# A change to a kernel

A Trainium2 kernel in raw Bass. Each change is traced through the code before it is run; then its result is given, and at the end why.

## The inputs

From the reference program:

~~~python
D_MODEL = 1024
BATCH = 1
SEQ = 256
DEPTH = 2
N_MIXERS = 4
N_CONV = (DEPTH + 3) // N_MIXERS
N_SGU = (DEPTH + 2) // N_MIXERS
N_GDN = (DEPTH + 1) // N_MIXERS
N_MLA = DEPTH // N_MIXERS
N_DENSE = (DEPTH + 1) // 2
N_MOE = DEPTH // 2
DEEPNORM_ALPHA = (2 * DEPTH) ** 0.25
DEEPNORM_BETA = (8 * DEPTH) ** -0.25
CONV_WIDTH = 31
SGU_CHUNK = 128
SGU_GROUPS = 8
SGU_HALF = 2 * D_MODEL
GDN_HEADS = 8
GDN_DK = 128
GDN_DV = 128
GDN_CONV = 4
GDN_CHUNK = 64
GDN_QKV = 2 * GDN_HEADS * GDN_DK + GDN_HEADS * GDN_DV
GDN_PROJ = GDN_QKV + GDN_HEADS * GDN_DV + 2 * GDN_HEADS
MLA_HEADS = 8
MLA_Q_RANK = 512
MLA_KV_RANK = 256
MLA_NOPE = 128
MLA_ROPE = 64
MLA_V = 128
ROPE_THETA = 10000.0
Q_BLOCK = 128
FFN_HIDDEN = 7 * D_MODEL // 2
N_EXPERTS = 8
TOP_K = 2
MOE_BLOCK = 256
kernel_name = "hybrid_conv_sgu_gdn_mla_moe_deepnorm_adaln"
~~~

The reference program's inputs, by name, type and shape:

~~~text
x: float32 [1, 256, 1024]
c: float32 [1, 1024]
positions: int32 [1, 256]
ada_w: float32 [2, 1024, 6144]
ada_b: float32 [2, 6144]
ln_g: float32 [2, 2, 1024]
ln_b: float32 [2, 2, 1024]
conv_w_in: float32 [1, 1024, 2048]
conv_dw: float32 [1, 31, 1024]
conv_dw_b: float32 [1, 1024]
conv_ln_g: float32 [1, 1024]
conv_ln_b: float32 [1, 1024]
conv_w_out: float32 [1, 1024, 1024]
sgu_w_in: float32 [1, 1024, 4096]
sgu_b_in: float32 [1, 4096]
sgu_ln_g: float32 [1, 2048]
sgu_ln_b: float32 [1, 2048]
sgu_w_s: float32 [1, 8, 128, 128]
sgu_b_s: float32 [1, 8, 128]
sgu_w_out: float32 [1, 2048, 1024]
gdn_w_in: float32 [0, 1024, 4112]
gdn_conv: float32 [0, 4, 3072]
gdn_a_log: float32 [0, 8]
gdn_dt_bias: float32 [0, 8]
gdn_norm_g: float32 [0, 128]
gdn_w_out: float32 [0, 1024, 1024]
mla_w_in: float32 [0, 1024, 832]
mla_q_norm_g: float32 [0, 512]
mla_kv_norm_g: float32 [0, 256]
mla_w_uq: float32 [0, 512, 1536]
mla_w_ukv: float32 [0, 256, 2048]
mla_w_out: float32 [0, 1024, 1024]
ffn_w_in: float32 [1, 1024, 7168]
ffn_w_out: float32 [1, 3584, 1024]
moe_router: float32 [1, 1024, 8]
moe_w_in: float32 [1, 8, 1024, 7168]
moe_w_out: float32 [1, 8, 3584, 1024]
~~~

## The kernel

This version passes the check below. Parts that the changes do not touch are left out, as marked.

~~~python
from contextlib import ExitStack
import concourse.bass as bass
from concourse import mybir
ALU = mybir.AluOpType
ACT = mybir.ActivationFunctionType
F32 = mybir.dt.float32
F32R = mybir.dt.float32r
I32 = mybir.dt.int32
U32 = mybir.dt.uint32
P = 128
BANK = 512
SLOTS = 7
UNIT = 2048
HALF = UNIT // 2
def hybrid_trunk(nc, x, c, ada_w, ada_b, ln_g, ln_b, conv_w_in, conv_dw, conv_dw_b, conv_ln_g,
                 conv_ln_b, conv_w_out, sgu_w_in, sgu_b_in, sgu_ln_g, sgu_ln_b, sgu_w_s, sgu_b_s,
                 sgu_w_out, ffn_w_in, ffn_w_out, moe_router, moe_w_in, moe_w_out, out):
    _, S, D = x.shape
    NT = S // P
    KC = D // P
    F = ffn_w_out.shape[1]
    NJ = F // BANK
    FC = F // P
    E = moe_router.shape[2]
    TAPS = conv_dw.shape[1]
    PADL = TAPS - 1
    HS = sgu_w_out.shape[1]
    HC = HS // P
    G = sgu_w_s.shape[1]
    GW = HS // G
    DEPTH = ada_w.shape[0]
    ALPHA = (2 * DEPTH) ** 0.25
    SEG = 6
    ADB = SEG * D // BANK
    XS = 32
    CAP = P + XS
    NCOL = E + 4
    INU = 4 * NJ
    OUTU = FC // 2
    FFU = INU + OUTU
    DVE_CH = 5
    DIAGS = (KC - DVE_CH) * TAPS
    assert S <= 2 * CAP and E * CAP >= S and 4 * (CAP + 1) > 2 * S
    assert NT == 2 and KC == 8 and FC % 4 == 0 and FFU % SLOTS == 0 and SEG * D // P == 48
    def in_unit(w, col, kh):
        return w.rearrange("(k p) n -> p k n", p=P)[:, 4 * kh:4 * kh + 4, col:col + BANK]
    def out_unit(w, m):
        return w.rearrange("(k p) n -> p k n", p=P)[:, 2 * m:2 * m + 2, :]
    units, ada_at, split_at = [], [], []
    def add_ada(layer, b):
        for kh in range(2):
            ada_at.append(len(units))
            units.append(("ada", len(ada_at) - 1, in_unit(ada_w[layer], b * BANK, kh)))
    def add_split(ap):
        split_at.append(len(units))
        units.append(("split", len(split_at) - 1, ap))
# ... lines 57 to 64 left out
    CONV_OUT = len(split_at)
    for m in range(KC // 2):
        add_split(out_unit(conv_w_out[0], m))
    FFN = len(split_at)
# ... lines 69 to 75 left out
    SGU = len(split_at)
# ... lines 77 to 79 left out
    SGU_OUT = len(split_at)
    for m in range(HC // 2):
        add_split(out_unit(sgu_w_out[0], m))
    MOE = len(split_at)
    MOE_AT = len(units)
    assert MOE_AT % SLOTS == 0 and MOE % 2 == 0
    with ExitStack() as ctx:
        def sem(name):
            return ctx.enter_context(nc.semaphore(name))
        def sb(name, shape, dt=F32):
            return ctx.enter_context(nc.sbuf_tensor(name, shape, dt))
# ... lines 91 to 93 left out
        xs = sb("xs", [P, NT, D])
# ... lines 95 to 102 left out
        iota = sb("iota", [P, P])
# ... lines 104 to 118 left out
        ps = ctx.enter_context(nc.psum_tensor("ps", [P, 8, BANK], F32))
        ARENA = 80
        sb("arena", [P, ARENA * 256])
        base = nc.sbuf_base - ARENA * 1024
        def at(kib, name, shape, dt=F32):
            return nc.alloc_sbuf_tensor_at(name, shape, dt, offset=int(base + kib * 1024))
# ... lines 125 to 148 left out
        hid_lo = at(52, "hid_lo", [P, FC, S], F32R)
        vv = at(24, "vv", [P, NT, HS])
        uu = at(40, "uu", [P, NT, HS])
        s_lng = at(56, "s_lng", [P, HS])
        s_lnb = at(64, "s_lnb", [P, HS])
        brow = at(72, "brow", [P, 2, BANK])
        uT_hi = at(0, "uT_hi", [P, HC, S], F32R)
        uT_lo = at(56, "uT_lo", [P, HC, S], F32R)
        acc = at(0, "acc", [P, NT, D])
        oneh = at(8, "oneh", [P, NT, P])
        ggate = at(9, "ggate", [P, NT, P])
        ggT = at(10, "ggT", [P, 2 * NT, P])
        xe32 = at(24, "xe32", [P, KC, P])
        xe_hi = at(28, "xe_hi", [P, KC, P], F32R)
        xe_lo = at(32, "xe_lo", [P, KC, P], F32R)
        eh_hi = at(36, "eh_hi", [P, FC, P], F32R)
        eh_lo = at(50, "eh_lo", [P, FC, P], F32R)
        ye = at(64, "ye", [P, D])
        e_sil = at(68, "e_sil", [P, 1, BANK])
        e_hid = at(70, "e_hid", [P, 1, BANK])
        hidx_T = at(16, "hidx_T", [P, FC, XS])
        xx = at(20, "xx", [P, KC, XS])
        ggx = at(21, "ggx", [P, NT, P])
        yex = at(72, "yex", [P, D])
        silx = at(76, "silx", [P, P])
        hidx = at(76.5, "hidx", [P, P])
        onehx = at(77, "onehx", [P, NT, XS])
        iotax = at(77.5, "iotax", [P, P])
        small_at = [12 * 1024]
        def small(name, cols, dt=F32):
            t = nc.alloc_sbuf_tensor_at(name, [P, *cols], dt, offset=base + small_at[0])
            n = 4
            for d in cols:
                n *= d
            small_at[0] += (n + 31) // 32 * 32
            assert small_at[0] <= 16 * 1024
            return t
# ... lines 186 to 199 left out
        before = small("before", [E])
# ... lines 201 to 204 left out
        XF = 8
        meta = small("meta", [XF + 1 + NCOL])
        metai = small("metai", [XF + 1 + NCOL], I32)
        landed = [sem(f"landed{i}") for i in range(SLOTS)]
        x_landed, vec_landed, misc_landed = sem("x_landed"), sem("vec_landed"), sem("misc_landed")
        rows_landed, gb_landed = sem("rows_landed"), sem("gb_landed")
        sln_landed = sem("sln_landed")
        brow_landed = [sem("brow_landed0"), sem("brow_landed1")]
        stored = sem("stored")
        consts, pool_step, ws_masked = sem("consts"), sem("pool_step"), sem("ws_masked")
        hi_ready, lo_ready, half_used = sem("hi_ready"), sem("lo_ready"), sem("half_used")
        ada_used, ada_copied, ada_sums, ada_out = sem("ada_used"), sem("ada_copied"), sem("ada_sums"), sem("ada_out")
        vec_ps, vec_out, ws_ps, ws_out = sem("vec_ps"), sem("vec_out"), sem("ws_ps"), sem("ws_out")
        csil_ready, modb_ready, iota_ready = sem("csil_ready"), sem("modb_ready"), sem("iota_ready")
        pad_zero = sem("pad_zero")
        xT_ps, h32_out, h_ready = sem("xT_ps"), sem("h32_out"), sem("h_ready")
        sig_out, glu_out, diag_ready, diag_used = sem("sig_out"), sem("glu_out"), sem("diag_ready"), sem("diag_used")
        taps_out, dconv_out = sem("taps_out"), sem("dconv_out")
        mean_ps, centred, squared, var_ps, cvar, cdev, normed, cact, y_ready = (
# ... lines 224 to 231 left out
        logit_ps, mdif, mgate, mask_ready, rank_ps, meta_ready = (
            sem(n) for n in ("logit_ps", "mdif", "mgate", "mask_ready", "rank_ps", "meta_ready"))
        pick_ready, picked_ps, xe32_out, xe_ready = (
            sem(n) for n in ("pick_ready", "picked_ps", "xe32_out", "xe_ready"))
        ggT_ps, ggT_out, ye_ready, spread_ps, acc_out = (
            sem(n) for n in ("ggT_ps", "ggT_out", "ye_ready", "spread_ps", "acc_out"))
        dve_step, dve_turn, dve_last = sem("dve_step"), sem("dve_turn"), sem("dve_last")
        SB = ((6, 7), (4, 5))
        XB = (4, 2)
        YB = (6, 0)
        def flat(t):
            return t.rearrange("p a b -> p (a b)")
        def tok(t):
            return slice(t * P, (t + 1) * P)
        def wait_landed(eng, pos):
            eng.wait_ge(landed[pos % SLOTS], 16 * (pos // SLOTS + 1))
        block = ctx.enter_context(nc.Block())
        @block.sync
        def _(sp):
            for r0, n, vec in ((0, 48, ada_b[0]), (48, 48, ada_b[1]), (96, 8, c[0]), (104, 8, conv_dw_b[0]),
                               (112, 8, conv_ln_g[0]), (120, 8, conv_ln_b[0])):
                sp.dma_start(vecs[r0:r0 + n, :], vec.rearrange("(j p) -> j p", p=P)).then_inc(vec_landed, 16)
            sp.dma_start(vecs2[0:24, :], ln_g.rearrange("l n (j p) -> (l n j) p", p=P)[0:24, :]).then_inc(vec_landed, 16)
            sp.dma_start(vecs2[24:48, :], ln_b.rearrange("l n (j p) -> (l n j) p", p=P)[0:24, :]).then_inc(vec_landed, 16)
            for pos, (kind, n, src) in enumerate(units):
                if pos >= SLOTS:
                    k0, n0, _ = units[pos - SLOTS]
                    if k0 == "ada":
                        sp.wait_ge(ada_used, n0 + 1)
                    else:
                        sp.wait_ge(lo_ready, 2 * n0 + 2)
                dst = ring[:, pos % SLOTS, :].rearrange("p (k n) -> p k n", k=src.shape[1])
                sp.dma_start(dst, src).then_inc(landed[pos % SLOTS], 16)
                if pos == 1:
                    sp.dma_start(xs[:, :, :], x[0].rearrange("(t p) d -> p t d", p=P)).then_inc(x_landed, 16)
            w_in = moe_w_in[0].rearrange("e (k p) n -> e p k n", p=P)
            w_out = moe_w_out[0].rearrange("e (k p) n -> e p k n", p=P)
            def expert(e, i):
                for u in range(FFU):
                    sp.wait_ge(half_used, i * (2 * FFU) + (2 * (MOE + u - SLOTS) + 2))
                    if u < INU:
                        j, part, kh = u // 4, (u % 4) // 2, u % 2
                        src = w_in[bass.ds(e, 1), :, 4 * kh:4 * kh + 4, part * F + j * BANK:part * F + (j + 1) * BANK]
                    else:
                        src = w_out[bass.ds(e, 1), :, 2 * (u - INU):2 * (u - INU) + 2, :]
                    k = src.shape[2]
                    src = src.rearrange("e p k n -> (e p) k n")
                    dst = ring[:, u % SLOTS, :].rearrange("p (k n) -> p k n", k=k)
                    sp.dma_start(dst, src).then_inc(landed[u % SLOTS], 16)
            with sp.Fori(0, E) as i:
                expert(i, i)
            sp.wait_ge(meta_ready, 1)
            items = sp.value_load(metai[0:1, 4:5], min_val=E, max_val=NCOL - 1)
            with sp.If(items > E):
                with sp.Fori(E, items) as i:
                    e = sp.value_load(metai[0:1, bass.ds(i - E, 1)], min_val=0, max_val=E - 1)
                    expert(e, i)
                sp.nop()
            for t in range(NT):
                sp.wait_ge(x_ready, 2 * 3 + t + 1)
                sp.dma_start(out[0, tok(t), :], xs[:, t, :]).then_inc(stored, 16)
            sp.wait_ge(stored, 16 * NT)
        @block.gpsimd
        def _(pool):
            pool.memset(ident[:, :], 0.0).then_inc(pool_step, 1)
            pool.memset(ones[:, :], 1.0).then_inc(pool_step, 1)
            pool.memset(tri[:, :], 0.0).then_inc(pool_step, 1)
            pool.memset(sel4[:, :], 0.0).then_inc(pool_step, 1)
            pool.iota(iota_i[:, :], pattern=[[1, P]], base=0, channel_multiplier=0).then_inc(pool_step, 1)
            pool.wait_ge(pool_step, 5)
            pool.affine_select(out=ident[:, :], in_=ident[:, :], compare_op=ALU.not_equal, fill=1.0, base=0,
# ... lines 303 to 319 left out
            def norm_rows(q):
                pool.wait_ge(rows_used, q)
                pool.dma_start(lng[:, :], ln_g[q // 2, q % 2].partition_broadcast(P)).then_inc(rows_landed, 16)
                pool.dma_start(lnb[:, :], ln_b[q // 2, q % 2].partition_broadcast(P)).then_inc(rows_landed, 16)
# ... lines 324 to 337 left out
        def _(pe):
            def three(o, a_hi, a_lo, b_hi, b_lo, start, stop):
                nc.tensor.matmul(o, a_hi, b_hi, start=start, stop=False)
                nc.tensor.matmul(o, a_hi, b_lo, start=False, stop=False)
                return nc.tensor.matmul(o, a_lo, b_hi, start=False, stop=stop)
            def ada_rows(n, bank):
                if n:
                    pe.wait_ge(ada_copied, n)
                for kh in range(2):
                    pos = ada_at[2 * n + kh]
                    wait_landed(pe, pos)
                    for g in range(4):
                        mm = nc.tensor.matmul(ps[32 * g:32 * g + 32, bank, :], csil[:, 4 * kh + g, :],
                                              ring[:, pos % SLOTS, g * BANK:(g + 1) * BANK],
                                              start=(kh == 0), stop=(kh == 1), skip_group_check=True)
                    mm.then_inc(ada_used, 1)
            def ada_finish(n, bank):
                b = n % ADB
                pe.wait_ge(ada_copied, n + 1)
                if b // 2 in (2, 5):
                    mm = nc.tensor.matmul(ps[:, bank, :], sel4[:, :], modrow[:, :], start=True, stop=True)
                else:
                    for j in range(4):
                        mm = nc.tensor.matmul(ps[:, bank, 4 * b + j:4 * b + j + 1], modrow[:, tok(j)],
                                              sel4[:, 0:1], start=True, stop=True)
                mm.then_inc(ada_sums, 1)
            def turn_x(q, t):
                if q:
                    pe.wait_ge(x_ready, 2 * (q - 1) + t + 1)
                for k in range(KC):
                    mm = nc.tensor.transpose(ps[:, XB[t] + k // 4, (k % 4) * P:(k % 4 + 1) * P],
                                             xs[:, t, tok(k)], ident[:, :])
                mm.then_inc(xT_ps, 1)
            def out_unit_rows(h, hb, a_hi, a_lo, kc, nt, first, last, extra=None):
                pe.wait_ge(lo_ready, h + 1)
                for t in range(nt):
                    for dh in range(2):
                        mm = three(ps[:, YB[t] + dh, :], a_hi[:, kc, tok(t)], a_lo[:, kc, tok(t)],
                                   w_hi[:, hb, dh * BANK:(dh + 1) * BANK], w_lo[:, hb, dh * BANK:(dh + 1) * BANK],
                                   first, last)
                if extra is not None:
                    mm = extra_out(extra, hb % 2, kc)
                mm.then_inc(half_used, 1)
            def in_half_rows(hb, a_hi, a_lo, k0, t, bank):
                for kk in range(2):
                    k = k0 + kk
                    mm = three(ps[:, bank + t, :], a_hi[:, k, tok(t)], a_lo[:, k, tok(t)],
                               w_hi[:, hb, kk * BANK:(kk + 1) * BANK], w_lo[:, hb, kk * BANK:(kk + 1) * BANK],
                               k == 0, k == KC - 1)
                return mm
            def in_unit_rows(h, hb, a_hi, a_lo, k0, nt, bank, extra=None):
                pe.wait_ge(lo_ready, h + 1)
                for t in range(nt):
                    mm = in_half_rows(hb, a_hi, a_lo, k0, t, bank)
                if extra is not None:
                    mm = extra_in(extra, hb % 2, k0, bank + 1)
                mm.then_inc(half_used, 1)
            def first_block(h0, q):
                for t in range(NT):
                    pe.wait_ge(h_ready, 2 * q + t + 1)
                    for s in range(4):
                        if t == 0:
                            pe.wait_ge(lo_ready, h0 + s + 1)
                        if t == 0 and s == 1:
                            turn_x(q, 1)
                        mm = in_half_rows((h0 + s) % 4, hT_hi, hT_lo, 2 * s, t, 0)
                        if t:
                            mm.then_inc(half_used, 1)
# ... lines 406 to 419 left out
            def extra_in(slot, s, k0, bank):
                for kk in range(2):
                    for g in range(4):
                        w0 = s * HALF + kk * BANK + g * P
                        mm = nc.tensor.matmul(ps[32 * g:32 * g + 32, bank, 0:P], xx[:, k0 + kk, :],
                                              ring[:, slot, w0:w0 + P], start=(k0 + kk == 0),
                                              stop=(k0 + kk == KC - 1), skip_group_check=True)
                return mm
            def extra_out(slot, s, kc):
                for g in range(4):
                    w0 = s * HALF + g * (D // 4)
                    mm = nc.tensor.matmul(ps[32 * g:32 * g + 32, 1, 0:D // 4], hidx_T[:, kc, :],
                                          ring[:, slot, w0:w0 + D // 4], start=(kc == 0), stop=(kc == FC - 1),
                                          skip_group_check=True)
                return mm
            def swiglu(h0, c0, nt, a_hi, a_lo, hid, e_hi, e_lo, after, extra=False):
                for u in range(FFU):
                    j, b_part, kh = u // 4, (u % 4) // 2, u % 2
                    if nt == NT and u < 2:
                        if u == 0:
                            first_block(h0, 1)
                    elif nt == NT and u >= FFU - 2:
                        if u == FFU - 2:
                            last_rows(h0 + (2 * FFU - 4), e_hi, e_lo, FC)
                    elif u < INU:
                        if kh == 0:
                            pe.wait_ge(hid_out if b_part else silu_out, c0 + j)
                        for s in range(2):
                            in_unit_rows(h0 + (2 * u + s), (2 * u + s) % 4, a_hi, a_lo, 4 * kh + 2 * s, nt,
                                         2 * b_part, u % SLOTS if extra else None)
                    else:
                        for s in range(2):
                            kc = 2 * (u - INU) + s
                            if kc % 4 == 0:
                                pe.wait_ge(hidT_lo, c0 + (kc // 4 + 1))
                            if u == INU and s == 0:
                                pe.wait_ge(silu_out, c0 + NJ)
                            out_unit_rows(h0 + (2 * u + s), (2 * u + s) % 4, e_hi, e_lo, kc, nt,
                                          kc == 0, kc == FC - 1, u % SLOTS if extra else None)
                    if u % 4 == 1 and 5 <= u <= INU + 1:
                        j = (u - 5) // 4
                        pe.wait_ge(hid_out, c0 + (j + 1))
                        pe.wait_ge(hidT_lo, c0 + j)
                        for t in range(nt):
                            for f in range(4):
                                mm = nc.tensor.transpose(ps[:, 4 + t, f * P:(f + 1) * P], hid[:, t, tok(f)],
                                                         ident[:, :])
                        if nt == 1:
                            mm = nc.tensor.transpose(ps[:, 5, 0:P], hidx[:, :], ident[:, :])
                        mm.then_inc(hidT_ps, 1)
                    after(u)
# ... lines 471 to 498 left out
            for i in range(8):
                blk, part, kh = i // 4, (i % 4) // 2, i % 2
                if blk and kh == 0:
                    pe.wait_ge(glu_out if part else sig_out, 1)
                for s in range(2):
                    h = 2 * i + s
                    pe.wait_ge(lo_ready, h + 1)
                    for ch in range(4):
                        for kk in range(2):
                            k = 4 * kh + 2 * s + kk
                            w = slice(kk * BANK + ch * P, kk * BANK + (ch + 1) * P)
                            mm = three(ps[:, 4 * part + ch, 0:S], w_hi[:, h % 4, w], w_lo[:, h % 4, w],
                                       hT_hi[:, k, :], hT_lo[:, k, :], k == 0, k == KC - 1)
                    mm.then_inc(half_used, 1)
            pe.wait_ge(glu_out, 2)
            for n in range(4, ADB):
# ... lines 515 to 523 left out
            for n, ch in enumerate(order):
                if n in (0, 5):
                    pe.wait_ge(taps_out, 2 if n == 0 else 5)
                if n == 2:
                    pe.wait_ge(dconv_out, KC - DVE_CH)
# ... lines 529 to 543 left out
            def ada_between(u):
                if u < INU and u % 2 and u // 2 < ADB:
                    ada_rows(ADB + u // 2, 6)
                if u < INU and u % 2 == 0 and 1 <= u // 2 <= ADB:
                    n = ADB + u // 2 - 1
                    pe.wait_ge(ada_out, n)
                    ada_finish(n, 7)
                if u == INU - 1:
                    pe.wait_ge(ada_out, 2 * ADB)
# ... lines 553 to 570 left out
            for r in range(2 * NT * 2):
                t, m = r % 2, r // 2
                pe.wait_ge(gated, NT if r else NT)
                if r >= 4:
                    pe.wait_ge(uT_lo_out, r - 3)
# ... lines 576 to 596 left out
            nc.tensor.matmul(ps[:, 7, 0:E], tri[:, :], mask[:, 0, :], start=True, stop=True)
            nc.tensor.matmul(ps[:, 7, E:2 * E], ones[:, :], mask[:, 0, :], start=True, stop=False)
            nc.tensor.matmul(ps[:, 7, E:2 * E], tri[:, :], mask[:, 1, :], start=False, stop=True)
            nc.tensor.matmul(ps[:, 7, 2 * E:3 * E], ones[:, :], mask[:, 0, :], start=True, stop=False)
            nc.tensor.matmul(ps[:, 7, 2 * E:3 * E], ones[:, :], mask[:, 1, :], start=False, stop=True)\
                .then_inc(rank_ps, 1)
            def pick():
                for k in range(KC):
                    for t in range(NT):
                        nc.tensor.matmul(ps[:, 2 * (k // 4), (k % 4) * P:(k % 4 + 1) * P],
                                         xs[:, t, tok(k)], oneh[:, t, :], start=(t == 0), stop=(t == NT - 1))
                for k in range(KC):
                    for t in range(NT):
                        mm = nc.tensor.matmul(ps[:, 3, k * XS:(k + 1) * XS], xs[:, t, tok(k)], onehx[:, t, :],
                                              start=(t == 0), stop=(t == NT - 1))
                mm.then_inc(picked_ps, 1)
            def spread(extra):
                for t in range(NT):
                    for dh in range(2):
                        cols = slice(dh * BANK, (dh + 1) * BANK)
                        mm = nc.tensor.matmul(ps[:, SB[t][dh], :], ggT[:, t, :], ye[:, cols], start=True,
                                              stop=not extra)
                        if extra:
                            mm = nc.tensor.matmul(ps[:, SB[t][dh], :], ggT[:, NT + t, :], yex[:, cols],
                                                  start=False, stop=True)
                mm.then_inc(spread_ps, 1)
            def spread_last(flag):
                with pe.If(flag > 0):
                    spread(True)
                with pe.Else():
                    spread(False)
                pe.nop()
# ... lines 629 to 662 left out
        def _(act):
            def split(pos_slot, landed_count, h, hb, first):
                if first:
                    act.wait_ge(landed[pos_slot], landed_count)
                return nc.scalar.activation(w_hi[:, hb, :], ring[:, pos_slot, (hb % 2) * HALF:(hb % 2 + 1) * HALF],
                                            ACT.Copy).then_inc(hi_ready, 1)
            def split_unit(n):
                pos = split_at[n]
                for s in range(2):
                    h = 2 * n + s
                    if h >= 4:
                        act.wait_ge(half_used, h - 3)
                    split(pos % SLOTS, 16 * (pos // SLOTS + 1), h, h % 4, s == 0)
            def ada_copy(n, bank):
                act.wait_ge(ada_used, 2 * n + 2)
                if n:
                    act.wait_ge(ada_sums, n)
                nc.scalar.activation(modrow[:, :], ps[:, bank, :], ACT.Copy).then_inc(ada_copied, 1)
            def modulate(q, gain, shift, tiles=(0, 1)):
                for t in tiles:
                    act.wait_ge(xT_ps, 2 * q + t + 1)
                    if t == 0 and q == 0:
                        act.wait_ge(ada_out, 4)
                    elif t == 0:
                        act.wait_ge(ab_ready, q)
                    for k in range(KC):
                        op = nc.scalar.activation(h32[:, k, tok(t)], ps[:, XB[t] + k // 4, (k % 4) * P:(k % 4 + 1) * P],
                                                  ACT.Identity, bias=shift[:, k:k + 1], scale=gain[:, k:k + 1])
                    op.then_inc(h32_out, 1)
            def deviation(q, t):
                act.wait_ge(var_ready, 2 * q + t + 1)
                nc.scalar.activation(dev[:, t:t + 1], var[:, t:t + 1], ACT.Sqrt).then_inc(dev_ready, 1)
            def next_stage(q, n):
                split_unit(n)
                deviation(q, 0)
                split_unit(n + 1)
                modulate(q + 1, ab[:, q, 0, :], ab[:, q, 1, :], (0,))
                deviation(q, 1)
                modulate(q + 1, ab[:, q, 0, :], ab[:, q, 1, :], (1,))
            def swiglu(h0, c0, nt, unit, sil, e_hi, after):
                for u in range(FFU):
                    unit(u)
                    if u % 4 == 3 and u < INU:
                        j = (u - 3) // 4
                        act.wait_ge(half_used, h0 + 2 * (4 * j + 2))
                        act.wait_ge(hid_out, c0 + j)
                        op = nc.scalar.activation(sil[:, 0:nt, :], ps[:, 0:nt, :], ACT.Silu)
                        if nt == 1:
                            op = nc.scalar.activation(silx[:, :], ps[:, 1, 0:P], ACT.Silu)
                        op.then_inc(silu_out, 1)
                    if u % 4 == 3 and 7 <= u <= INU + 3:
                        j = (u - 7) // 4
                        act.wait_ge(hidT_ps, c0 + (j + 1))
                        if nt == 1:
                            nc.scalar.activation(hidx_T[:, 4 * j:4 * j + 4, :],
                                                 ps[:, 5, 0:P].rearrange("p (k n) -> p k n", k=4), ACT.Copy)
                        for t in range(nt):
                            op = nc.scalar.activation(e_hi[:, 4 * j:4 * j + 4, tok(t)],
                                                      ps[:, 4 + t, :].rearrange("p (k n) -> p k n", k=4), ACT.Copy)
                        op.then_inc(hidT_hi, 1)
                    after(u)
# ... lines 724 to 739 left out
            for i in range(2, 8):
                split_unit(i)
                if i % 4 == 3:
                    blk = i // 4
                    act.wait_ge(half_used, 8 * blk + 4)
                    if blk:
                        act.wait_ge(glu_out, 1)
# ... lines 747 to 774 left out
            def ffn_unit(u):
                if u >= 2:
                    split_unit(FFN + u)
            def ada_between(u):
                if u % 2 and 0 <= (u - 3) // 2 < ADB and u >= 3:
                    ada_copy(ADB + (u - 3) // 2, 6)
            swiglu(2 * FFN, 0, NT, ffn_unit, f_sil, hid_hi, ada_between)
            next_stage(1, SGU)
            def gelu(q):
                act.wait_ge(zb_out, q + 1)
                z = vv if q < 4 else uu
                nc.scalar.activation(z[:, :, (q % 4) * BANK:(q % 4 + 1) * BANK],
                                     z[:, :, (q % 4) * BANK:(q % 4 + 1) * BANK], ACT.Gelu).then_inc(gelu_out, 1)
# ... lines 788 to 803 left out
            def moe_unit(i):
                def unit(u):
                    for s in range(2):
                        act.wait_ge(half_used, i * (2 * FFU) + (2 * (MOE + u) + s - 3))
                        split(u % SLOTS, i * (16 * FFU // SLOTS) + 16 * ((MOE_AT + u) // SLOTS + 1), None,
                              (2 * u + s) % 4, s == 0)
                return unit
            deviation(2, 0)
            modulate(3, ab[:, 2, 0, :], ab[:, 2, 1, :], (0,))
            deviation(2, 1)
            modulate(3, ab[:, 2, 0, :], ab[:, 2, 1, :], (1,))
            act.wait_ge(mdif, 1)
            nc.scalar.activation(tgate[:, :, 0:1], tdif[:, :, :], ACT.Sigmoid, scale=-1.0).then_inc(mgate, 1)
            nc.scalar.activation(tgate[:, :, 1:2], tdif[:, :, :], ACT.Sigmoid).then_inc(mgate, 1)
            def modulate_item():
                for k in range(KC):
                    op = nc.scalar.activation(xe32[:, k, :], ps[:, 2 * (k // 4), (k % 4) * P:(k % 4 + 1) * P],
                                              ACT.Identity, bias=ab[:, 2, 1, k:k + 1], scale=ab[:, 2, 0, k:k + 1])
                op.then_inc(xe32_out, 1)
            act.wait_ge(picked_ps, 1)
            modulate_item()
            act.wait_ge(meta_ready, 1)
            items = act.value_load(metai[0:1, 4:5], min_val=E, max_val=NCOL - 1)
            with act.Fori(0, items) as i:
                def between(u):
                    if u == 6:
                        act.wait_ge(ggT_ps, i + 1)
                        nc.scalar.activation(ggT[:, :, :], ps[:, 6, :].rearrange("p (t n) -> p t n", t=2 * NT),
                                             ACT.Copy).then_inc(ggT_out, 1)
                    if u == INU + 5:
                        act.wait_ge(picked_ps, i + 2)
                        modulate_item()
                swiglu(i * (2 * FFU) + 2 * MOE, i * NJ + NJ, 1, moe_unit(i), e_sil, eh_hi, between)
# ... lines 837 to 841 left out
        def _(dve):
            steps = [0]
            def link(ins):
                steps[0] += 1
                ins.then_inc(dve_step, 1)
                dve.wait_ge(dve_step, steps[0])
            def split_unit(n):
                for s in range(2):
                    h = 2 * n + s
                    dve.wait_ge(hi_ready, h + 1)
                    if h >= 4:
                        dve.wait_ge(half_used, h - 3)
                    nc.vector.tensor_tensor(w_lo[:, h % 4, :],
                                            ring[:, split_at[n] % SLOTS, s * HALF:(s + 1) * HALF],
                                            w_hi[:, h % 4, :].bitcast(F32), ALU.subtract).then_inc(lo_ready, 1)
            def ada_take(n, bank):
                layer, b = n // ADB, n % ADB
                dve.wait_ge(ada_sums, n + 1)
                if b // 2 in (2, 5):
                    row = g1row[:, :] if b // 2 == 2 else g2row[:, layer, :]
                    row = row[:, (b % 2) * BANK:(b % 2 + 1) * BANK]
                    dve.wait_ge(gb_landed, 64 if layer else 48)
                    op = nc.vector.scalar_tensor_tensor(out=row, in0=ps[:, bank, :], scalar=1.0, in1=row,
                                                        op0=ALU.add, op1=ALU.add)
# ... lines 866 to 870 left out
            def split_h(q, t):
                dve.wait_ge(h32_out, 2 * q + t + 1)
                link(nc.vector.tensor_copy(hT_hi[:, :, tok(t)], h32[:, :, tok(t)]))
                nc.vector.tensor_tensor(hT_lo[:, :, tok(t)], h32[:, :, tok(t)],
                                        hT_hi[:, :, tok(t)].bitcast(F32), ALU.subtract).then_inc(h_ready, 1)
            def merge(q, layer, sh, sc):
                link(nc.vector.tensor_tensor(ab[:, q, 0, :], lncols[:, 0, q, :], mods[:, layer, sc, :], ALU.mult))
                link(nc.vector.tensor_tensor(ab[:, q, 1, :], lncols[:, 1, q, :], mods[:, layer, sc, :], ALU.mult))
                nc.vector.tensor_tensor(ab[:, q, 1, :], ab[:, q, 1, :], mods[:, layer, sh, :], ALU.add)\
                    .then_inc(ab_ready, 1)
            def variance(t, row, width, ready):
                n = width // BANK
                for k in range(n):
                    op = nc.vector.bn_stats(stats[:, t, k, :], row[:, k * BANK:(k + 1) * BANK])
                link(op)
                link(nc.vector.bn_aggr(mv[:, t, :], stats[:, t, 0:n, :].rearrange("p a b -> p (a b)")))
                nc.vector.tensor_scalar(var[:, t:t + 1], mv[:, t, 1:2], 1e-5, None, ALU.add).then_inc(ready, 1)
            def standardise(t, row, out_row, ready, count):
                dve.wait_ge(ready, count)
                link(nc.vector.reciprocal(rstd[:, t:t + 1], dev[:, t:t + 1]))
                return nc.vector.tensor_scalar(out_row, row, mv[:, t, 0:1], rstd[:, t:t + 1], ALU.subtract, ALU.mult)
            def residual(q, t, grow):
                if t == 0:
                    dve.wait_ge(y_done, q + 1)
                else:
                    dve.wait_ge(half_used, 2 * (FFN, SGU, MOE)[q])
                ztmp = ztmp_late if q == 2 else ztmp_early
                y = ps[:, YB[t]:YB[t] + 2, :].rearrange("p a b -> p (a b)")
                link(nc.vector.tensor_tensor(ztmp[:, t, :], y, grow, ALU.mult))
                link(nc.vector.scalar_tensor_tensor(out=xs[:, t, :], in0=xs[:, t, :], scalar=ALPHA,
                                                    in1=ztmp[:, t, :], op0=ALU.mult, op1=ALU.add))
                variance(t, xs[:, t, :], D, var_ready)
            def next_stage(q, grow, n):
                residual(q, 0, grow)
                split_unit(n)
                standardise(0, xs[:, 0, :], xs[:, 0, :], dev_ready, 2 * q + 1).then_inc(x_ready, 1)
                residual(q, 1, grow)
                split_h(q + 1, 0)
                standardise(1, xs[:, 1, :], xs[:, 1, :], dev_ready, 2 * q + 2).then_inc(x_ready, 1)
                split_unit(n + 1)
                split_h(q + 1, 1)
            def gain_and_bias(q):
                dve.wait_ge(rows_landed, 32 * (q + 1))
                dve.wait_ge(xT_ps, 2 * (q + 1) + 2)
                for t in range(NT):
                    link(nc.vector.tensor_tensor(xs[:, t, :], xs[:, t, :], lng[:, :], ALU.mult))
                    op = nc.vector.tensor_tensor(xs[:, t, :], xs[:, t, :], lnb[:, :], ALU.add)
                op.then_inc(rows_used, 1)
                dve.wait_ge(rows_used, q + 1)
            def swiglu(h0, c0, nt, unit, sil, hid, e_hi, e_lo, after):
                for u in range(FFU):
                    unit(u)
                    if u % 4 == 1 and 5 <= u <= INU + 1:
                        j = (u - 5) // 4
                        dve.wait_ge(half_used, h0 + 2 * (4 * j + 4))
                        dve.wait_ge(silu_out, c0 + (j + 1))
                        dve.wait_ge(hidT_ps, c0 + j)
                        op = nc.vector.tensor_tensor(hid[:, 0:nt, :], ps[:, 2:2 + nt, :], sil[:, 0:nt, :], ALU.mult)
                        if nt == 1:
                            op = nc.vector.tensor_tensor(hidx[:, :], ps[:, 3, 0:P], silx[:, :], ALU.mult)
                        op.then_inc(hid_out, 1)
                    if u % 4 == 3 and 7 <= u <= INU + 3:
                        j = (u - 7) // 4
                        dve.wait_ge(hidT_hi, c0 + (j + 1))
                        for t in range(nt):
                            op = nc.vector.tensor_tensor(e_lo[:, 4 * j:4 * j + 4, tok(t)],
                                                         ps[:, 4 + t, :].rearrange("p (k n) -> p k n", k=4),
                                                         e_hi[:, 4 * j:4 * j + 4, tok(t)].bitcast(F32), ALU.subtract)
                        op.then_inc(hidT_lo, 1)
                    after(u)
# ... lines 941 to 965 left out
            def glu(blk):
                dve.wait_ge(sig_out, blk + 1)
                dve.wait_ge(half_used, 8 * blk + 8)
                nc.vector.tensor_tensor(ypad[:, 4 * blk:4 * blk + 4, PADL:], ps[:, 4:8, 0:S], sig[:, :, :],
                                        ALU.mult).then_inc(glu_out, 1)
# ... lines 971 to 984 left out
            def taps_done(channels):
                dve.wait_ge(dve_step, max(tap_step[ch] for ch in channels))
                nc.vector.memset(cst[:, 3, 0:1], 0.0).then_inc(taps_out, len(channels))
# ... lines 988 to 1038 left out
            def ffn_unit(u):
                if u >= 2:
                    split_unit(FFN + u)
            def ada_between(u):
                if u % 2 == 0 and u >= 4 and (u - 4) // 2 < ADB:
                    ada_take(ADB + (u - 4) // 2, 7)
                if u == 6:
                    gain_and_bias(0)
                if u == INU + 2:
                    dve.wait_ge(ada_out, 2 * ADB)
                    merge(1, 1, 0, 1)
                    merge(2, 1, 3, 4)
            swiglu(2 * FFN, 0, NT, ffn_unit, f_sil, f_hid, hid_hi, hid_lo, ada_between)
            next_stage(1, g2row[:, 0, :], SGU)
            def add_bias(q):
                dve.wait_ge(half_used, 2 * (SGU + 2 * q + 2))
                dve.wait_ge(brow_landed[q % 2], 16 * (q // 2 + 1))
                z = vv if q < 4 else uu
                for t in range(NT):
                    op = nc.vector.tensor_tensor(z[:, t, (q % 4) * BANK:(q % 4 + 1) * BANK],
                                                 ps[:, 2 * (q % 2) + t, :], brow[:, q % 2, :], ALU.add)
                op.then_inc(zb_out, 1)
# ... lines 1061 to 1092 left out
            for t in range(NT):
                residual(2, t, g1row[:, :])
                standardise(t, xs[:, t, :], xs[:, t, :], dev_ready, 4 + t + 1).then_inc(x_ready, 1)
            for a, v in ((over, 0.0), (dest, -1.0), (gcol, 0.0)):
                nc.vector.memset(a[:, :, :], v)
# ... lines 1098 to 1128 left out
            for t in range(NT):
                op = nc.vector.scalar_tensor_tensor(out=rank1[:, t, :], in0=ps[:, 7, t * E:(t + 1) * E], scalar=1.0,
                                                    in1=mask[:, t, :], op0=ALU.add, op1=ALU.mult)
            link(op)
            nc.vector.tensor_scalar(dest[:, :, 0:E], rank1[:, :, :], 1.0, None, ALU.subtract)
            link(nc.vector.tensor_copy(gcol[:, :, 0:E], gate[:, :, :]))
            def choose(item):
                for t in range(NT):
                    d = dest[:, t, item]
                    nc.vector.tensor_scalar(oneh[:, t, :], iota[:, :], d, None, ALU.is_equal)
                    op = nc.vector.tensor_scalar(ggate[:, t, :], iota[:, :], d, gcol[:, t, item],
                                                 ALU.is_equal, ALU.mult)
                    nc.vector.tensor_scalar(onehx[:, t, :], iotax[:, 0:XS], d, None, ALU.is_equal)
                    op = nc.vector.tensor_scalar(ggx[:, t, :], iotax[:, :], d, gcol[:, t, item],
                                                 ALU.is_equal, ALU.mult)
                op.then_inc(pick_ready, 1)
            def modulate_extra(step, n):
                dve.wait_ge(picked_ps, n)
                gain, shift = (ab[:, 2, v, :].unsqueeze(2).broadcast_to([P, KC, XS]) for v in range(2))
                step(nc.vector.tensor_tensor(xx[:, :, :], ps[:, 3, 0:KC * XS].rearrange("p (k n) -> p k n", k=KC), gain,
                                             ALU.mult))
                nc.vector.tensor_tensor(xx[:, :, :], xx[:, :, :], shift, ALU.add)
            def split_item(step):
                step(nc.vector.tensor_copy(xe_hi[:, :, :], xe32[:, :, :]))
                nc.vector.tensor_tensor(xe_lo[:, :, :], xe32[:, :, :], xe_hi[:, :, :].bitcast(F32), ALU.subtract)\
                    .then_inc(xe_ready, 1)
            def take_rows():
                for g in range(4):
                    q, cols = slice(32 * g, 32 * g + 32), slice(g * (D // 4), (g + 1) * (D // 4))
                    nc.vector.tensor_tensor(yex[q, cols], ps[q, 1, 0:D // 4], g2row[q, 1, cols], ALU.mult)
                nc.vector.tensor_tensor(ye[:, :], ps[:, 6:8, :].rearrange("p a b -> p (a b)"), g2row[:, 1, :],
                                        ALU.mult).then_inc(ye_ready, 1)
            def add_rows():
                for t in range(NT):
                    for dh in range(2):
                        a = acc[:, t, dh * BANK:(dh + 1) * BANK]
                        op = nc.vector.tensor_tensor(a, ps[:, SB[t][dh], :], a, ALU.add)
                op.then_inc(acc_out, 1)
# ... lines 1167 to 1176 left out
                op = nc.vector.scalar_tensor_tensor(out=oh[:, m, :], in0=before[:, :], scalar=float(m),
                                                    in1=over[:, 0, E:], op0=ALU.is_equal, op1=ALU.mult)
            link(op)
            for m in range(3):
                op = nc.vector.tensor_tensor_reduce(junk[:, 5 * m, :], oh[:, m, :], iota[:, 0:E], 1.0, 0.0, ALU.mult,
                                                    ALU.add, meta[:, m:m + 1])
            link(op)
            nc.vector.tensor_copy(metai[:, :], meta[:, :]).then_inc(meta_ready, 1)
            modulate_extra(link, 1)
            dve.wait_ge(xe32_out, 1)
            split_item(link)
            for m in range(3):
                for t in range(NT):
                    nc.vector.tensor_tensor_reduce(junk[:, 5 * m + 1 + 2 * t, :], oh[:, m, :], excess[:, t, :], 1.0,
                                                   -1.0, ALU.mult, ALU.add, dest[:, t, E + m:E + m + 1])
                    op = nc.vector.tensor_tensor_reduce(junk[:, 5 * m + 2 + 2 * t, :], oh[:, m, :], gate[:, t, :], 1.0,
                                                        0.0, ALU.mult, ALU.add, gcol[:, t, E + m:E + m + 1])
            link(op)
            dve.wait_ge(rows_landed, 96)
# ... lines 1196 to 1209 left out
            TURN = 2
            with dve.Fori(0, items) as i:
                turn = [0]
                def step(ins):
                    turn[0] += 1
                    ins.then_inc(dve_turn, 1)
                    dve.wait_ge(dve_turn, i * TURN + turn[0])
                def unit(u):
                    for s in range(2):
                        hb = (2 * u + s) % 4
                        dve.wait_ge(hi_ready, i * (2 * FFU) + (2 * (MOE + u) + s + 1))
                        dve.wait_ge(half_used, i * (2 * FFU) + (2 * (MOE + u) + s - 3))
                        nc.vector.tensor_tensor(w_lo[:, hb, :], ring[:, u % SLOTS, s * HALF:(s + 1) * HALF],
                                                w_hi[:, hb, :].bitcast(F32), ALU.subtract).then_inc(lo_ready, 1)
                def between(u):
                    if u == 0:
                        dve.wait_ge(half_used, i * (2 * FFU) + 2 * MOE)
                        take_rows()
                    if u == 3:
                        dve.wait_ge(spread_ps, i + 1)
                        add_rows()
                    if u == INU - 1:
                        dve.wait_ge(ggT_ps, i + 1)
                        choose(bass.ds(i + 1, 1))
                    if u == INU + 5:
                        modulate_extra(step, i + 2)
                        dve.wait_ge(xe32_out, i + 2)
                        split_item(step)
                swiglu(i * (2 * FFU) + 2 * MOE, i * NJ + NJ, 1, unit, e_sil, e_hid, eh_hi, eh_lo, between)
                assert turn[0] == TURN
            dve.wait_ge(half_used, items * (2 * FFU) + 2 * MOE)
            take_rows()
            dve.wait_ge(spread_ps, items + 1)
            add_rows()
            dve.wait_ge(acc_out, items + 1)
            for t in range(NT):
                variance(t, acc[:, t, :], D, var_ready)
            dve.wait_ge(rows_landed, 128)
            for t in range(NT):
                link(standardise(t, acc[:, t, :], xs[:, t, :], dev_ready, 6 + t + 1))
                link(nc.vector.tensor_tensor(xs[:, t, :], xs[:, t, :], lng[:, :], ALU.mult))
                nc.vector.tensor_tensor(xs[:, t, :], xs[:, t, :], lnb[:, :], ALU.add).then_inc(x_ready, 1)
_INS = ["x", "c", "ada_w", "ada_b", "ln_g", "ln_b", "conv_w_in", "conv_dw", "conv_dw_b", "conv_ln_g", "conv_ln_b",
        "conv_w_out", "sgu_w_in", "sgu_b_in", "sgu_ln_g", "sgu_ln_b", "sgu_w_s", "sgu_b_s", "sgu_w_out",
        "ffn_w_in", "ffn_w_out", "moe_router", "moe_w_in", "moe_w_out"]
def kernel(**inputs):
# ... lines 1256 to 1261 left out
    for name in _INS:
        a = _np.ascontiguousarray(inputs[name])
        arrays[f"in_{name}"] = a
        args.append(nc.dram_tensor(f"in_{name}", a.shape, _mybir.dt.from_np(a.dtype), kind="ExternalInput").ap())
    shape = inputs["x"].shape
    out = nc.dram_tensor("out_x", shape, _mybir.dt.float32, kind="ExternalOutput").ap()
# ... lines 1268 to 1271 left out
~~~

## The check

Each version is built for the chip and then run in the instruction-level simulator with its race detector on. The run must end, and the outputs must be finite and agree with the reference within bounds. A version can fail by a data race, a semaphore race, a deadlock, NaN or inf, wrong values, a read of memory that it has not written, or a refusal by the build. The simulator fills memory that was never written with NaN and refuses most reads of bytes that still belong to an earlier tile.

## Change 1, to the kernel above

~~~diff
--- before.py
+++ after.py
@@ -155,7 +155,7 @@
         uT_hi = at(0, "uT_hi", [P, HC, S], F32R)
         uT_lo = at(56, "uT_lo", [P, HC, S], F32R)
         acc = at(0, "acc", [P, NT, D])
-        oneh = at(8, "oneh", [P, NT, P])
+        oneh = at(22, "oneh", [P, NT, CAP])
         ggate = at(9, "ggate", [P, NT, P])
         ggT = at(10, "ggT", [P, 2 * NT, P])
         xe32 = at(24, "xe32", [P, KC, P])
@@ -172,7 +172,6 @@
         yex = at(72, "yex", [P, D])
         silx = at(76, "silx", [P, P])
         hidx = at(76.5, "hidx", [P, P])
-        onehx = at(77, "onehx", [P, NT, XS])
         iotax = at(77.5, "iotax", [P, P])
         small_at = [12 * 1024]
         def small(name, cols, dt=F32):
@@ -211,6 +210,7 @@
         sln_landed = sem("sln_landed")
         brow_landed = [sem("brow_landed0"), sem("brow_landed1")]
         stored = sem("stored")
+        lo_seen = sem("lo_seen")
         consts, pool_step, ws_masked = sem("consts"), sem("pool_step"), sem("ws_masked")
         hi_ready, lo_ready, half_used = sem("hi_ready"), sem("lo_ready"), sem("half_used")
         ada_used, ada_copied, ada_sums, ada_out = sem("ada_used"), sem("ada_copied"), sem("ada_sums"), sem("ada_out")
@@ -238,6 +238,7 @@
         dve_step, dve_turn, dve_last = sem("dve_step"), sem("dve_turn"), sem("dve_last")
         SB = ((6, 7), (4, 5))
         XB = (4, 2)
+        PB = (0, 2, 3)
         YB = (6, 0)
         def flat(t):
             return t.rearrange("p a b -> p (a b)")
@@ -266,9 +267,15 @@
                     sp.dma_start(xs[:, :, :], x[0].rearrange("(t p) d -> p t d", p=P)).then_inc(x_landed, 16)
             w_in = moe_w_in[0].rearrange("e (k p) n -> e p k n", p=P)
             w_out = moe_w_out[0].rearrange("e (k p) n -> e p k n", p=P)
-            def expert(e, i):
+            def expert(e, i, wholly):
                 for u in range(FFU):
-                    sp.wait_ge(half_used, i * (2 * FFU) + (2 * (MOE + u - SLOTS) + 2))
+                    h = 2 * (MOE + u - SLOTS) + 2
+                    if wholly is None:
+                        sp.wait_ge(half_used, i * (2 * FFU) + h)
+                    else:
+                        sp.wait_ge(lo_ready, i * (2 * FFU) + h)
+                        sp.sem_inc(lo_seen, 1)
+                        sp.wait_ge(half_used, (i * (2 * FFU) + wholly[u >= SLOTS]) + (h - 4))
                     if u < INU:
                         j, part, kh = u // 4, (u % 4) // 2, u % 2
                         src = w_in[bass.ds(e, 1), :, 4 * kh:4 * kh + 4, part * F + j * BANK:part * F + (j + 1) * BANK]
@@ -278,14 +285,18 @@
                     src = src.rearrange("e p k n -> (e p) k n")
                     dst = ring[:, u % SLOTS, :].rearrange("p (k n) -> p k n", k=k)
                     sp.dma_start(dst, src).then_inc(landed[u % SLOTS], 16)
-            with sp.Fori(0, E) as i:
-                expert(i, i)
+            def freed(i):
+                return [sp.value_load(metai[0:1, bass.ds(i + (XF + v), 1)], min_val=0, max_val=1) * 4
+                        for v in range(2)]
+            expert(0, 0, None)
             sp.wait_ge(meta_ready, 1)
+            with sp.Fori(1, E) as i:
+                expert(i, i, freed(i))
             items = sp.value_load(metai[0:1, 4:5], min_val=E, max_val=NCOL - 1)
             with sp.If(items > E):
                 with sp.Fori(E, items) as i:
                     e = sp.value_load(metai[0:1, bass.ds(i - E, 1)], min_val=0, max_val=E - 1)
-                    expert(e, i)
+                    expert(e, i, freed(i))
                 sp.nop()
             for t in range(NT):
                 sp.wait_ge(x_ready, 2 * 3 + t + 1)
@@ -603,12 +614,8 @@
             def pick():
                 for k in range(KC):
                     for t in range(NT):
-                        nc.tensor.matmul(ps[:, 2 * (k // 4), (k % 4) * P:(k % 4 + 1) * P],
-                                         xs[:, t, tok(k)], oneh[:, t, :], start=(t == 0), stop=(t == NT - 1))
-                for k in range(KC):
-                    for t in range(NT):
-                        mm = nc.tensor.matmul(ps[:, 3, k * XS:(k + 1) * XS], xs[:, t, tok(k)], onehx[:, t, :],
-                                              start=(t == 0), stop=(t == NT - 1))
+                        mm = nc.tensor.matmul(ps[:, PB[k // 3], (k % 3) * CAP:(k % 3 + 1) * CAP],
+                                              xs[:, t, tok(k)], oneh[:, t, :], start=(t == 0), stop=(t == NT - 1))
                 mm.then_inc(picked_ps, 1)
             def spread(extra):
                 for t in range(NT):
@@ -817,7 +824,7 @@
             nc.scalar.activation(tgate[:, :, 1:2], tdif[:, :, :], ACT.Sigmoid).then_inc(mgate, 1)
             def modulate_item():
                 for k in range(KC):
-                    op = nc.scalar.activation(xe32[:, k, :], ps[:, 2 * (k // 4), (k % 4) * P:(k % 4 + 1) * P],
+                    op = nc.scalar.activation(xe32[:, k, :], ps[:, PB[k // 3], (k % 3) * CAP:(k % 3) * CAP + P],
                                               ACT.Identity, bias=ab[:, 2, 1, k:k + 1], scale=ab[:, 2, 0, k:k + 1])
                 op.then_inc(xe32_out, 1)
             act.wait_ge(picked_ps, 1)
@@ -1135,18 +1142,21 @@
             def choose(item):
                 for t in range(NT):
                     d = dest[:, t, item]
-                    nc.vector.tensor_scalar(oneh[:, t, :], iota[:, :], d, None, ALU.is_equal)
+                    nc.vector.tensor_scalar(oneh[:, t, 0:P], iota[:, :], d, None, ALU.is_equal)
                     op = nc.vector.tensor_scalar(ggate[:, t, :], iota[:, :], d, gcol[:, t, item],
                                                  ALU.is_equal, ALU.mult)
-                    nc.vector.tensor_scalar(onehx[:, t, :], iotax[:, 0:XS], d, None, ALU.is_equal)
+                    nc.vector.tensor_scalar(oneh[:, t, P:CAP], iotax[:, 0:XS], d, None, ALU.is_equal)
                     op = nc.vector.tensor_scalar(ggx[:, t, :], iotax[:, :], d, gcol[:, t, item],
                                                  ALU.is_equal, ALU.mult)
                 op.then_inc(pick_ready, 1)
             def modulate_extra(step, n):
-                dve.wait_ge(picked_ps, n)
+                dve.wait_ge(xe32_out, n)
                 gain, shift = (ab[:, 2, v, :].unsqueeze(2).broadcast_to([P, KC, XS]) for v in range(2))
-                step(nc.vector.tensor_tensor(xx[:, :, :], ps[:, 3, 0:KC * XS].rearrange("p (k n) -> p k n", k=KC), gain,
-                                             ALU.mult))
+                for b in range(3):
+                    k = slice(3 * b, min(3 * b + 3, KC))
+                    picked = ps[:, PB[b], 0:(k.stop - k.start) * CAP].rearrange("p (k n) -> p k n", n=CAP)
+                    op = nc.vector.tensor_tensor(xx[:, k, :], picked[:, :, P:CAP], gain[:, k, :], ALU.mult)
+                step(op)
                 nc.vector.tensor_tensor(xx[:, :, :], xx[:, :, :], shift, ALU.add)
             def split_item(step):
                 step(nc.vector.tensor_copy(xe_hi[:, :, :], xe32[:, :, :]))
@@ -1183,7 +1193,6 @@
             link(op)
             nc.vector.tensor_copy(metai[:, :], meta[:, :]).then_inc(meta_ready, 1)
             modulate_extra(link, 1)
-            dve.wait_ge(xe32_out, 1)
             split_item(link)
             for m in range(3):
                 for t in range(NT):
@@ -1233,7 +1242,6 @@
                         choose(bass.ds(i + 1, 1))
                     if u == INU + 5:
                         modulate_extra(step, i + 2)
-                        dve.wait_ge(xe32_out, i + 2)
                         split_item(step)
                 swiglu(i * (2 * FFU) + 2 * MOE, i * NJ + NJ, 1, unit, e_sil, e_hid, eh_hi, eh_lo, between)
                 assert turn[0] == TURN
~~~

### Trace

1. Hunks in order.
 - `oneh` moves from 8 KiB to 22 KiB and widens to `[P, NT, CAP]`.
 - `onehx` at 77 KiB goes.
 - Semaphore `lo_seen` is added, and `PB = (0, 2, 3)` names PSUM banks.
 - `expert` gains `wholly`: units of items from 1 on wait on `lo_ready`, then on `half_used` with a loaded flag.
 - `freed(i)` loads two words of `metai`; item 0 runs before the `meta_ready` wait.
 - `pick` becomes one group of N = CAP per k, in banks 0, 2, 3.
 - `modulate_item` reads the new columns.
 - `choose` writes both parts of `oneh`.
 - `modulate_extra` waits `xe32_out` and reads three banks in three ops. Two later `xe32_out` waits go.

2. Constants: D = 1024, KC = 8, F = 3584, NJ = 7, FC = 28, INU = 28, OUTU = 14, FFU = 42, E = 8, NCOL = 12, CAP = 160, `2 * FFU` = 84.

3. Does `oneh` overlap a live tile? It takes 2*160*4 = 1280 bytes per partition, 22 to 23.25 KiB. Neighbours: `xx` at 20 takes 8*32*4 = 1024 bytes, `ggx` at 21 takes 1024 and ends at 22, and `xe32` starts at 24. `hidx_T` ends at 19.5 and `acc` at 8. `uT_hi` (0 to 16) and `vv` (24 to 40) do not reach it. Lines 125 to 148 are left out and may place earlier-stage tiles there; nothing printed does.

4. Is every element of `oneh` written before `pick` reads it? `choose` writes `oneh[:, t, 0:P]` from `iota` and `oneh[:, t, P:CAP]` from `iotax[:, 0:XS]`, both t. The `pick_ready` increment sits on the last op of the function, after all of these on Vector's in-order queue. The bytes and the name are covered.

5. Is `oneh` overwritten under a pick? In the loop `choose(bass.ds(i + 1, 1))` follows `dve.wait_ge(ggT_ps, i + 1)`. The PE lines that place pick against the ggT transposes are left out, but the old `oneh` had this same lifetime, so the move changes no ordering. The new extra columns replace `onehx`, read by the same pick and written by the same `choose`.

6. Pick geometry. k = 0..2 go to bank 0 at columns 0, 160, 320, ending at 480. k = 3..5 go to bank 2. k = 6, 7 go to bank 3, ending at 320. Each output stays in one bank of 512 fp32. Does a start clear another open group? The Trainium skill's PSUM page says a `first_mm` clears bits over the whole bank and keeps the data. For each k, t = 0 starts and t = 1 stops before the next k starts, so no two groups are open together, and finished columns keep their data.

7. `modulate_item` reads `(k % 3) * CAP` to `+ P` in `PB[k // 3]`: for k = 5, bank 2 columns 320 to 448; for k = 7, bank 3 columns 160 to 288. These are the first 128 columns of each group. `modulate_extra` for b = 2 has k = slice(6, 8), reads 320 columns as two rows of 160 and takes 128 to 160. Shapes are [P, 2, 32] on the output, picked and gain sides. One PSUM input plus one SBUF input is legal, and the SBUF operands begin at partition 0.

8. Can Scalar and Vector now collide on a bank? Previously Scalar read banks 0 and 2 while Vector read bank 3; now both read all three. The skill's PSUM page says that even two reads by different engines on one bank and quadrant collide. Vector's first line is now `dve.wait_ge(xe32_out, n)`, and that increment is attached to `modulate_item`'s last activation. For n = 1 it follows the first call; for i = 0 in the loop, n = 2 is met by the second; for the last item n = items + 1. Scalar's reads are finished, and its later reads at this stage are of banks 4 and 5 for `hidT`. The wait on `xe32_out` closes the question.

9. Is dropping the `picked_ps` wait safe? Scalar does `act.wait_ge(picked_ps, ...)` before those activations, so `xe32_out` carries the ordering on to Vector. The two removed waits had the same counts, 1 and i + 2, and guarded `split_item`, which still follows.

10. Can PE overwrite the banks before Vector finishes its new reads of 0 and 2? `xe_ready` is on the last op of `split_item`, after the three reads in program order, and `step(op)` waits the third in between. The next item's inputs are `xe_hi`, `xe_lo` and `xx`, which PE cannot use before that signal. The PE wait itself is in left-out lines; bank 3 already depended on it.

11. The three ops before `step(op)` write disjoint `xx` slices; the next op reads all. Only the third is signalled. Vector's queue is strict FIFO per the skill's PSUM page, and a later op is started after the pipe drains, with a semaphore wait on the last one; all three have landed. Turns per trip: one here, one in `split_item`, equal to `TURN = 2`. The link version adds one as before.

12. Does the earlier `xe32_out` wait create a cycle? Scalar at `INU + 5` needs `picked_ps` i + 2, whose `choose` Vector issued at `INU - 1`. Vector reaches `modulate_extra` at `INU + 5` and used to wait for `xe32_out` two ops later. Scalar's step needs nothing from those two ops. No cycle.

13. Ring refill. For u the reused slot held unit u - 7, whose last half gives count h = 2*(MOE + u - 7) + 2. `lo_ready` at i*84 + h means Vector's subtract of that half is done; Vector waited `hi_ready`, so Scalar's read is done too. PE's ordinary rows read `w_hi` and `w_lo`, so only `extra_in` and `extra_out` read `ring`. With flag 1 the wait is i*84 + 4 + h - 4, the old count. With flag 0 it is h - 4, which Vector had itself already required for its last half.

14. Are the flags the right ones? `freed(i)` gives words XF + i and XF + 1 + i. For u < 7 the slot belongs to item i - 1, index 0; for u >= 7 to item i, index 1. With `meta` sized XF + 1 + NCOL = 21, an entry XF + 1 + j per item j fits. First trip i = 1: words 9 and 10. Middle i = 5: 13 and 14. Last i = 10: 18 and 19, below 21. The writer of these columns and PE's branch on extras lie in left-out lines; the unused-looking size and `spread_last(flag)` agree with this layout.

15. Is `metai` written before the loads? `sp.wait_ge(meta_ready, 1)` precedes every `freed`. Item 0 is issued beforehand with the old waits. Its units depend on item 0's compute, which depends on Vector's metadata, not on SP reaching that wait. `meta_ready` does not need item 1's weights, so no deadlock.

16. Semaphores: `lo_ready` grows only on Vector, `half_used` only on PE. `lo_seen` is incremented by SP and nobody waits on it. `landed` for a slot gains its next 16 only after `lo_ready`, which required the earlier landing through Scalar, so counts cannot mix.

17. Weighing: no fault is established. The riskiest new access is the weight DMA refilling a slot before PE finishes an item with extra rows; `sp.wait_ge(half_used, (i * (2 * FFU) + wholly[u >= SLOTS]) + (h - 4))` closes it where the flag is 1. The remaining doubt is the unseen writer of the flags. The forecast is a pass.

Verdict before the run: it passes the check (chance of passing: 84 in 100).

### Result

The version passed the check.

## Why change 1 passed

A near version failed with a data race:

~~~text
PsumBankConflict: PSUM bank conflict (core 0): Activation READ(ps) and the earlier DVE READ(ps) both use PSUM bank 0, partitions 0-31, and nothing orders them: the earlier instruction is DVE instruction #581 and engine Activation is only synchronized with DVE instructions through #562.
Prior Instruction I-9811 : DVE TensorTensor wait:S[picked_ps]>=1 out=[dt.float32@xx_94_set:[[256, 128], [1, 96]]] in=[dt.float32@ps_set+128:[[4096, 128], [160, 3], [1, 32]], dt.float32@ab_set+32:[[48, 128], [1, 3], [0, 32]]] op=AluOpType.mult 
[cut]
~~~

From that version to this one:

~~~diff
--- before.py
+++ after.py
@@ -1151,5 +1151,5 @@
                 op.then_inc(pick_ready, 1)
             def modulate_extra(step, n):
-                dve.wait_ge(picked_ps, n)
+                dve.wait_ge(xe32_out, n)
                 gain, shift = (ab[:, 2, v, :].unsqueeze(2).broadcast_to([P, KC, XS]) for v in range(2))
                 for b in range(3):
@@ -1194,5 +1194,4 @@
             nc.vector.tensor_copy(metai[:, :], meta[:, :]).then_inc(meta_ready, 1)
             modulate_extra(link, 1)
-            dve.wait_ge(xe32_out, 1)
             split_item(link)
             for m in range(3):
@@ -1244,5 +1243,4 @@
                     if u == INU + 5:
                         modulate_extra(step, i + 2)
-                        dve.wait_ge(xe32_out, i + 2)
                         split_item(step)
                 swiglu(i * (2 * FFU) + 2 * MOE, i * NJ + NJ, 1, unit, e_sil, e_hid, eh_hi, eh_lo, between)
~~~

The easiest place to break is the reading of `picked`. Before the change Scalar read banks 0 and 2 and Vector bank 3. With `PB = (0, 2, 3)` both `modulate_item` and `modulate_extra` read all three. The rule is in the PSUM page: two engines on one bank and quadrant at once collide, reads against reads included. The message applies the same rule.

In the near version `modulate_extra` began with `dve.wait_ge(picked_ps, n)`. Scalar waits on that same semaphore, so PE's increment freed both engines together. The message shows it: a DVE TensorTensor with `wait:S[picked_ps]>=1` reads `ps` in bank 0 as `[160, 3], [1, 32]` (the b = 0 op), against an Activation READ of bank 0. That instruction's text is cut; likely it is an activation of `modulate_item`. The `xe32_out` waits stood after those reads, guarding only `split_item`.

Here `dve.wait_ge(xe32_out, n)` comes first. `op.then_inc(xe32_out, 1)` sits on the last activation, itself behind `picked_ps`, so the one wait orders Vector after PE and after Scalar's reads, and the two later waits become redundant. Before the change, separate banks protected the `picked_ps` wait.

On a chip. No chip run of this version is shown, and a pass in the simulator leaves that open.

The trace in hindsight. Step 8 decided it, and step 9 rightly closed the dropped `picked_ps` wait. One reason in step 8 is false: "its later reads at this stage are of banks 4 and 5". The last hidT read is at u = INU + 3 = 31, before u = 33. Scalar's next PSUM read is the next item's Silu at u = 3, of banks 0 and 1. It is safe: its `half_used` wait needs PE rows that wait on `lo_ready`, which Vector raises after these reads. That also closes step 10, left to unseen lines.

Step 11's "a later op is started after the pipe drains" is too broad: the Vector page says an op not held starts earlier; the semaphore on the third op carries it.

Step 14 guessed the flags' writer; the pass settles that for this input in the simulator only.

To carry over. When a change moves PSUM data so that two engines read the same bank, check that the second engine waits on the first one's last read, and not merely on the producer that both wait for.
